# A change to a kernel

A Trainium2 kernel in Tile for eight cores. Each change is traced through the code before it is run; then its result is given, and at the end why.

## The inputs

From the reference program:

~~~python
D_MODEL = 2048
BATCH = 1
SEQ = 256
DEPTH = 2
HEAD_DIM = 128
HA = 8
GA = 2
RA = HA // GA
HB = 8
WIN = 128
BLK = 128
GRID_W = 64
NA_KH = 8
NA_KW = 16
ROT_DIM = HEAD_DIM // 4
ROPE_THETA = 500000.0
D_FF = 5632
CONV_W = 3
EPS = 1e-6
NEG_INF = -1e30
QA_W = HA * HEAD_DIM
KA_W = GA * HEAD_DIM
QB_W = HB * HEAD_DIM
IN_SIZES = (QA_W, KA_W, KA_W, QB_W, QB_W, QB_W, D_MODEL, D_MODEL)
IN_COLS = QA_W + 2 * KA_W + 3 * QB_W + 2 * D_MODEL
kernel_name = "hybrid_window_gqa_neighbourhood_convffn_adaln"
_drawn_inputs = setup_float32
def setup_float32(seed: int = 0) -> dict:
    key = jax.random.key(0)
    ks = jax.random.split(key, 22)
    def nrm(k, shape, scale):
        return jax.random.normal(k, shape, jnp.float32) * scale
    L, D = DEPTH, D_MODEL
    return {
        "x": nrm(ks[0], (BATCH, SEQ, D), 1.0),
        "c": nrm(ks[1], (BATCH, D), 1.0),
        "ada_w": nrm(ks[2], (L, D, 6 * D), 0.5 * D ** -0.5),
        "ada_b": nrm(ks[3], (L, 6 * D), 0.02),
        "norm_mix": 1.0 + nrm(ks[4], (L, D), 0.05),
        "norm_ffn": 1.0 + nrm(ks[5], (L, D), 0.05),
        "w_in": nrm(ks[6], (L, D, IN_COLS), D ** -0.5),
        "qn_a": 1.0 + nrm(ks[7], (L, HEAD_DIM), 0.05),
        "kn_a": 1.0 + nrm(ks[8], (L, HEAD_DIM), 0.05),
        "qn_b": 1.0 + nrm(ks[9], (L, HEAD_DIM), 0.05),
        "kn_b": 1.0 + nrm(ks[10], (L, HEAD_DIM), 0.05),
        "sink_a": nrm(ks[11], (L, HA), 1.0),
        "rel_bias_b": nrm(ks[12], (L, HB, 2 * NA_KH - 1, 2 * NA_KW - 1), 0.5),
        "w_proj_a": nrm(ks[13], (L, QA_W, D), QA_W ** -0.5),
        "w_proj_b": nrm(ks[14], (L, QB_W, D), QB_W ** -0.5),
        "w_out": nrm(ks[15], (L, D, D), D ** -0.5),
        "w_up": nrm(ks[16], (L, D, 2 * D_FF), D ** -0.5),
        "conv_w": nrm(ks[17], (L, CONV_W, 2 * D_FF), CONV_W ** -0.5),
        "conv_b": nrm(ks[18], (L, 2 * D_FF), 0.02),
        "w_down": nrm(ks[19], (L, D_FF, D), D_FF ** -0.5),
    }
def setup_float32(seed=0):
    import zlib
    import numpy as np
    out = dict(_drawn_inputs(seed))
    spreads = {}
    factors = {'norm_mix': 8.0,
     'qn_a': 8.0,
     'kn_a': 8.0,
     'qn_b': 8.0,
     'kn_b': 8.0,
     'sink_a': 8.0,
     'conv_b': 7.016}
    for name, (base, spread) in spreads.items():
        noise = np.random.default_rng([zlib.crc32(name.encode()), seed]).standard_normal(out[name].shape)
        drawn = base * np.exp(spread * noise) if base else spread * noise
        out[name] = __import__('jax').numpy.asarray(drawn.astype(out[name].dtype))
    for name, factor in factors.items():
        out[name] = (out[name] * factor).astype(out[name].dtype)
    return out
def setup_inputs():
    return {k: jnp.asarray(v).astype(jnp.bfloat16) for k, v in setup_float32(0).items()}
~~~

## The kernel

This version passes the check below. Parts that the changes do not touch are left out, as marked.

~~~python
from collections import deque
from contextlib import ExitStack
import ml_dtypes
import numpy as np
import concourse.bass as bass
import concourse.tile as tile
from concourse import mybir
A = mybir.AluOpType
AF = mybir.ActivationFunctionType
F32 = mybir.dt.float32
F32R = mybir.dt.float32r
F16 = mybir.dt.float16
U16 = mybir.dt.uint16
BF = mybir.dt.bfloat16
X = mybir.AxisListType.X
ENG = mybir.EngineType
ALL = [list(range(8))]
EPS = 1e-6
NEG = -1e30
FF = 5632
FC = 704
HALF = ((0, 128), (128, 128))
def input_shard_spec():
    c8 = ("core_a", "core_b", "hbm")
    return {
        "norm_mix": (None, c8),
        "norm_ffn": (None, c8),
        "w_proj_a": (None, None, c8),
        "w_proj_b": (None, None, c8),
        "w_out": (None, None, c8),
        "w_down": (None, c8, None),
    }
# ... lines 33 to 55 left out
    flag = np.zeros((2, 128, 2))
# ... lines 57 to 62 left out
def kernel(tc, ins, outs):
# ... lines 64 to 72 left out
    V = nc.vector
    with tc.sbuf_pool(name="const", bufs=1) as cp, tc.sbuf_pool(name="wts", bufs=1) as wp, \
            tc.sbuf_pool(name="work", bufs=1) as sp, tc.psum_pool(name="ps", bufs=1) as pp, \
            tc.tile_pool(name="dr", bufs=1, space=bass.MemoryType.DRAM) as dp, \
            tc.manual_schedule():
        def bank(tag="a", bufs=5):
            return pp.tile([128, 512], F32, name="pt_" + tag, tag=tag, bufs=bufs)
        def small():
            return bank("s", 2)
        def work(shape, dt, tag, bufs=2):
            return sp.tile(list(shape), dt, name=tag, tag=tag, bufs=bufs)
        def const(shape, dt, name):
            return cp.tile(list(shape), dt, name=name)
        dmas = []
        depth = [8]
        def load(dst, src):
            d = nc.sync.dma_start(out=dst, in_=src)
            if len(dmas) >= depth[0]:
                tc.add_manual_dep(d.ins, dmas[-depth[0]].ins.name,
                                  mybir.DependencyInfo(mybir.DependencyClass.Sync, mybir.DependencyReason.DATA),
                                  reason="queue depth")
            dmas.append(d)
        def ring(shape):
            return wp.tile(list(shape), BF, name="ring", tag="ring", bufs=12)
        fillers = deque()
        def fill(n):
            while n > 0 and fillers:
                try:
                    next(fillers[0])
                    n -= 1
                except StopIteration:
                    fillers.popleft()
        def drain(g):
            while g in fillers:
                fill(1)
        def filler(g):
            fillers.append(g)
            return g
# ... lines 111 to 117 left out
        flag = const([128, 2], F32, "flag")
        maskt = work([128, 512], BF, "PT", 2)
        snk = const([1, 4], BF, "snk")
        tabpad = work([15, 4, 128], BF, "P", 2)
        tabd = dp.tile([15, 4, 128], BF, name="tabd")
        xb = work([128, 2, 256], BF, "P", 2)
        def ada_tile():
            return wp.tile([128, 8, 256], BF, name="ada", tag="ada", bufs=4)
        D = nc.scalar.dma_start
        D(out=rc16[:], in_=ins["c"][0].rearrange("(k p) -> k p", p=128))
        D(out=cb[:], in_=nc.inline_tensor(b_np, name="tab_b")[:, :])
# ... lines 129 to 135 left out
        def ada_load(l, parts):
            for part in parts:
                for h in range(2):
                    w = ada_tile()
                    for q in range(2):
                        k0 = 8 * h + 4 * q
                        load(w[:, 4 * q:4 * q + 4, :],
                             ins["ada_w"][l][128 * k0:128 * k0 + 512, bass.ds(pid * 256 + part * 2048, 256)].rearrange(
                                 "(k p) c -> p k c", p=128))
                    adaw[l, part, h] = w
        ada_load(0, (1, 0))
        D(out=cf[:], in_=nc.inline_tensor(f_np, name="tab_f")[:, :])
# ... lines 148 to 150 left out
        D(out=r256[12:14, :], in_=ins["norm_mix"][:, :])
        D(out=r256[14:16, :], in_=ins["norm_ffn"][:, :])
# ... lines 153 to 168 left out
        ps = small()
# ... lines 170 to 185 left out
        def small_loads():
            for i, n in enumerate(("qn_a", "kn_a", "qn_b", "kn_b")):
                D(out=r128[2 * i:2 * i + 2, :], in_=ins[n][:, :])
            D(out=flag[:], in_=nc.inline_tensor(flag_np, name="tab_flag")[bass.ds(apid // 4, 1)].rearrange("o p f -> (o p) f"))
            D(out=xb[:], in_=ins["x"][0, :, bass.ds(apid * 256, 256)].rearrange("(t p) c -> p t c", p=128))
            for l in range(2):
                D(out=tabpad[:, 2 * l:2 * l + 2, 48:79],
                  in_=ins["rel_bias_b"][l, bass.ds((apid % 4) * 2, 2)].rearrange("h r c -> r h c"))
            D(out=snk[:].rearrange("o (l h) -> o l h", l=2),
              in_=ins["sink_a"][:, bass.ds((apid % 4) * 2, 2)].unsqueeze(0))
            D(out=trig[:].rearrange("p a t -> p (a t)"),
              in_=nc.inline_tensor(trig_np, name="tab_trig")[bass.ds(apid // 4, 1)].rearrange("o p f -> (o p) f"))
            D(out=maskt[:], in_=nc.inline_tensor(mask_np, name="tab_mask")[bass.ds(apid // 4, 1)].rearrange("o p f -> (o p) f"))
            for l in range(2):
                D(out=r704[3 * l:3 * l + 3],
                  in_=ins["conv_w"][l].rearrange("t (h c) -> t h c", h=2)[:, :, bass.ds(apid * FC, FC)])
            D(out=r704[6:8], in_=ins["conv_b"][:, :].rearrange("l (h c) -> l h c", h=2)[:, :, bass.ds(apid * FC, FC)])
        def bias_loads():
            nc.gpsimd.dma_start(out=tabd[:], in_=tabpad[:])
            for i in range(4):
                for rt in range(4):
                    src = bass.AP(tabd.tensor, tabd[:].offset + (4 + rt) * 512 + 128 * i, [[1, 64], [512, 4], [1, 64]])
                    D(out=brev[64 * (rt % 2):64 * (rt % 2) + 64, i, rt // 2, :].rearrange("p (i c) -> p i c", i=4), in_=src)
        small_loads()
        def bcast(ps, off, col, blocks):
            o = off
            for b, m in enumerate(blocks):
                if m == 1:
                    mm(ps[:, o:o + 1], ones[0:1, :], col[0:1, b:b + 1], start=True, stop=True)
                else:
                    dg = work([128, 128], F32, "diag")
                    V.tensor_scalar(dg[0:m, 0:m], ident[0:m, 0:m], col[0:m, b:b + 1], None, A.mult)
                    mm(ps[:, o:o + m], ones[0:m, :], dg[0:m, 0:m], start=True, stop=True)
                o += m
        pre = work([128, 256], F32, "pre")
        xT = work([128, 2, 256], F32, "xT")
        g1all = const([128, 8, 4], F32, "g1all")
        def modcol(l):
            if l not in mods:
                mods[l] = work([128, 6, 2], F32, "mod")
            return mods[l]
        def ada_gen(l, *parts):
            mod = modcol(l)
            s = bank("ada", 1)
            n = 0
            for z, part in enumerate(parts):
# ... lines 232 to 245 left out
        def gfac(l, part, base):
            g = work([128, 2], F32, "gfac")
            V.tensor_scalar(g[:], modcol(l)[:, part, :], 1.0, None, A.add)
            V.tensor_tensor(g[:], g[:], p256[:, :, base + l], A.mult)
            return g
        class Exchange:
            count = 0
            def __init__(self, dsts):
                self.es = ExitStack()
                self.dsts = dsts
                self.cc = self.es.enter_context(tc.collective(
                    replica_groups=ALL, shared_outs=[d[:] for d in dsts], sems=len(dsts),
                    stream=("even", "odd")[Exchange.count % 2]))
                Exchange.count += 1
                self.left = len(dsts)
            def send(self, i, src, pattern="R p f -> S p R f", how="repeat"):
                d = self.dsts[i]
                inc = self.cc.remote_dma_broadcast_einops(d[:], src, remote_sem=self.cc.sems[i], **{how: pattern})
                self.cc.wait_inc(self.cc.sems[i], inc, acquire=[d[:]])
                self.left -= 1
                if not self.left:
                    self.es.close()
                return d
# ... lines 269 to 273 left out
        ps = small()
# ... lines 275 to 302 left out
        brev = work([128, 4, 2, 256], BF, "ag", 5)
        koff = [((ppid + 6) // 8) * ((ppid * -1 + 11) // 8), (ppid + 6) // 8]
        def load_kc(dst, src, nk):
            for h in range(0, nk, 4):
                load(dst[:, h:h + 4, :], src[128 * h:128 * h + 512].rearrange("(k p) c -> p k c", p=128))
        def load_layer(l):
            w = {}
            f, r4 = pid // 4, pid % 4
            W = ins["w_in"][l]
            offs = dict(q=pid * 256 + f * 512, k=f * 1536 + f * r4 * 256 + 1024, v=f * 2304 + f * r4 * 256 + 1280,
                        ga=pid * 256 + 4608, gb=pid * 256 + 6656)
            def win(n):
                w[n] = ring([128, 16, 256])
                load_kc(w[n], W[:, bass.ds(offs[n], 256)], 16)
# ... lines 317 to 359 left out
            w["dn"] = dn
            return w
        def norm_dsts():
            return [work([128, 8, 258], F16, "ag", 5), work([128, 8, 256], F16, "ag", 5), work([8, 256], F32, "rows", 2)]
        class Norm:
            def __init__(self, x, g, sh, xc, first):
                self.x, self.g, self.sh, self.xc, self.first = x, g, sh, xc, first
                self.sq, self.msgs = [], []
            def make(self, t):
                msg = work([128, 2, 129 - t], F16, "msg", 2)
                for j in range(2):
                    V.scalar_tensor_tensor(msg[:, j, 1 - t:129 - t], self.x[:, j, 128 * t:128 * t + 128], self.g[:, j:j + 1],
                                           pre[:, 128 * t:128 * t + 128], A.mult, A.mult)
                    if t == 0:
                        V.tensor_copy(msg[:, j, 0:1], self.sh[:, j:j + 1])
                sq = work([128, 2, 128], F32R, "w1", 6)
                act(sq[:], self.x[:, :, 128 * t:128 * t + 128], AF.Square)
                self.sq.append(sq)
                self.msgs.append(msg)
            def send(self, t):
                self.xc.send(self.first + t, self.msgs[t][:].rearrange("p j t -> p (j t)"))
            def row(self):
                s = small()
                for t in range(2):
                    for j in range(2):
                        mm(s[0:1, 128 * t:128 * t + 128], onesr[:, 0:1], self.sq[t][:, j, :], start=t == 0 and j == 0,
                           stop=t == 1 and j == 1)
                row = work([1, 256], F32, "row", 1)
                V.scalar_tensor_tensor(row[:], s[0:1, 0:256], 256 * EPS, pre2[:], A.add, A.mult)
                self.xc.send(self.first + 2, row[:], "R p f -> S (R p) f")
        def recv_post(rows):
            s = small()
            mm(s[:, 0:256], ones[0:8, :], rows[:], start=True, stop=True)
            post = work([128, 256], F32, "post", 2)
            act(post[:], s[:, 0:256], AF.Ln, scale=1.0 / 2048)
            act(post[:], post[:], AF.Exp, scale=-0.5)
            return post
        def next_pre(post):
            npre, npre2 = work([128, 256], F32, "pre"), work([1, 256], F32, "pre2")
            V.tensor_tensor(npre[:], post[:], pre[:], A.mult)
            V.tensor_scalar(npre[:], npre[:], 1.0, None, A.min)
            V.tensor_tensor(npre2[:], npre[0:1, :], npre[0:1, :], A.mult)
            return npre, npre2
        def half_mm(ps, wt, c0, R, t, k):
            if t == 0:
                mm(ps[:, 0:129], wt[:, k, c0:c0 + 128], R[0][:, k // 2, 129 * (k % 2):129 * (k % 2) + 129], start=k == 0, stop=False)
            else:
                mm(ps[:, 129:257], wt[:, k, c0:c0 + 128], R[1][:, k // 2, 128 * (k % 2):128 * (k % 2) + 128], start=False,
                   stop=k == 15)
        def rec(ps, post, dst):
            V.tensor_tensor(dst, ps[:, 1:257], post[:], A.mult)
            c = work([128, 1], F32, "ccol", 8)
            V.tensor_copy(c[:], ps[:, 0:1])
            return c
        post = None
        R = None
        for l in range(2):
            if l == 0:
                w = load_layer(0)
            if l == 0:
                H = work([128, 16, 256], F16, "H", 2)
                HL = work([128, 16, 256], F16, "H", 2)
            def proj(wt, j, ps):
                for k in range(16):
                    if l == 0:
                        mm(ps[:, 1:257], wt[:, k, 128 * j:128 * j + 128], H[:, k, :], start=k == 0, stop=k == 15)
                    else:
                        for t in range(2):
                            half_mm(ps, wt, 128 * j, R, t, k)
                    yield
            v = work([128, 2, 256], F16, "v", 1)
            G = [work([128, 2, 256], F16, "gate%d" % j, 1) for j in range(2)]
            def v_gen():
                vT = work([128, 2, 256], F16, "P", 2)
                for i in range(2):
                    ps = bank()
                    yield from proj(w["v"], i, ps)
                    if l:
                        y = work([128, 256], F32, "w1", 6)
                        c = rec(ps, post, y[:])
                        act(vT[:, i, :], y[:], AF.Identity, bias=c[:])
                    else:
                        V.tensor_copy(vT[:, i, :], ps[:, 1:257])
                    yield
                yield
                ps = bank()
                for kt in range(2):
                    for i in range(2):
                        mm(ps[:, 256 * kt + 128 * i:256 * kt + 128 * i + 128], vT[:, i, 128 * kt:128 * kt + 128], ident16[:],
                           start=True, stop=True)
                V.tensor_copy(v[:].rearrange("p t c -> p (t c)"), ps[:])
                yield
            def gate_gen(j, b):
                ps = bank()
                yield from proj(w[("ga", "gb")[b]], j, ps)
                e = work([128, 256], F32, "w1", 6)
                if l:
                    V.tensor_tensor(e[:], ps[:, 1:257], post[:], A.mult)
                    c = work([128, 1], F32, "ccol", 8)
                    V.tensor_scalar(c[:], ps[:, 0:1], -1.0, None, A.mult)
                    act(e[:], e[:], AF.Exp, scale=-1.0, bias=c[:])
                else:
                    act(e[:], ps[:, 1:257], AF.Exp, scale=-1.0)
                act(e[:], e[:], AF.Ln, bias=1.0)
                act(G[j][:, b, :], e[:], AF.Exp, scale=-1.0)
                yield
            class Chain:
                def __init__(self, c, bks):
                    self.c, self.bks = c, bks
                def start(self):
                    g = qkg[:, self.c:self.c + 1]
                    self.sq = work([128, 512], F32R, "w2", 4)
                    self.qg = work([128, 512], F32, "qn", 2)
                    if l == 0:
                        act(self.sq[:], self.bks[0][:], AF.Square)
                        act(self.qg[:], self.bks[0][:], AF.Identity, scale=g)
                    else:
                        qf = work([128, 512], F32, "w2", 4)
                        cs_ = []
                        for i in range(2):
                            cs_.append(rec(self.bks[i], post, qf[:, 256 * i:256 * i + 256]))
                        cg = []
                        for i in range(2):
                            x_ = work([128, 1], F32, "ccol", 8)
                            V.tensor_tensor(x_[:], cs_[i][:], g, A.mult)
                            cg.append(x_)
                        for i in range(2):
                            z = slice(256 * i, 256 * i + 256)
                            act(self.sq[:, z], qf[:, z], AF.Square, bias=cs_[i][:])
                        for i in range(2):
                            z = slice(256 * i, 256 * i + 256)
                            act(self.qg[:, z], qf[:, z], AF.Identity, scale=g, bias=cg[i][:])
                def mid(self):
                    self.ss, self.s3 = small(), small()
                    mm(self.ss[:], onesr[:], self.sq[:], start=True, stop=True)
                    mm(self.s3[0:32, :], rot, self.qg[0:32, :], start=True, stop=True)
                def fin(self):
                    rr = work([128, 512], F32, "w2", 4)
                    act(rr[:], self.ss[:], AF.Ln, bias=epsc[:], scale=1.0 / 128)
                    act(rr[:], rr[:], AF.Exp, scale=-0.5)
                    qg = self.qg
                    q3 = qg[0:32].rearrange("p (h t) -> p h t", h=2)
                    t = work([32, 2, 256], F32, "w2", 4)
                    bc = lambda a: a.unsqueeze(1).broadcast_to([32, 2, 256])
                    V.tensor_tensor(q3, q3, bc(trig[:, 0, :]), A.mult)
                    V.tensor_tensor(t[:], self.s3[0:32].rearrange("p (h t) -> p h t", h=2), bc(trig[:, 1, :]), A.mult)
                    V.tensor_tensor(q3, q3, t[:], A.add)
                    qh = work([128, 512], F16, "qh", 2)
                    ql = None
                    if l == 0:
                        ql = work([128, 512], F16, "ql", 2)
                        V.tensor_tensor(qg[:], qg[:], rr[:], A.mult)
                        act(qh[:], qg[:], AF.Copy)
                        V.tensor_tensor(ql[:], qg[:], qh[:], A.subtract)
                    else:
                        V.tensor_tensor(qh[:], qg[:], rr[:], A.mult)
                    return qh, ql
            fill_order = [v_gen()] + ([ada_gen(0, 3)] if l == 0 else []) + [gate_gen(j, b) for b in range(2) for j in range(2)] + \
                [ada_gen(l, 4)]
            vg, gg = fill_order[0], fill_order[-5:-1]
            if l == 0:
                Kb, Qb = bank(), bank()
                def qk_mm(bk, wt, k):
                    for i in range(2):
                        for s_, src in enumerate((H, HL)):
                            mm(bk[:, 256 * i:256 * i + 256], wt[:, k, 128 * i:128 * i + 128], src[:, k, :],
                               start=k == 0 and i == 0 and s_ == 0, stop=k == 15 and i == 1 and s_ == 1)
                for k in range(16):
                    h32 = work([128, 256], F32, "w1", 6)
                    act(h32[:], xn[k // 4][:, k % 4, :], AF.Identity, bias=g1all[:, k // 2, 2 + k % 2:3 + k % 2],
                        scale=g1all[:, k // 2, k % 2:k % 2 + 1])
                    V.tensor_copy(H[:, k, :], h32[:])
                    V.tensor_tensor(HL[:, k, :], h32[:], H[:, k, :], A.subtract)
                    qk_mm(Kb, w["k"], k)
                bias_loads()
                ps = small()
                mm(ps[:, 0:8], r128[:], identb[0:8, 0:8], start=True, stop=True)
                mm(ps[:, 8:12], onesb[0:1, :], snk[:], start=True, stop=True)
                pc = const([128, 12], F32, "pc")
                V.tensor_copy(pc[:], ps[:, 0:12])
                qkg = const([128, 4], F32, "qkg")
                V.tensor_scalar(qkg[:], pc[:, 0:4], flag[:, 0:1], None, A.mult)
                V.scalar_tensor_tensor(qkg[:], pc[:, 4:8], flag[:, 1:2], qkg[:], A.mult, A.add)
                V.tensor_scalar(qkg[:, 0:2], qkg[:, 0:2], float(128 ** -0.5), None, A.mult)
                chk, chq = Chain(2, [Kb]), Chain(0, [Qb])
                chk.start()
# ... lines 546 to 553 left out
                    filler(g)
                kh, kl = chk.fin()
                chq.start()
                fill(8)
                chq.mid()
                snkc = const([128, 4], F32, "snkc")
                nflag = const([128, 1], F32, "nflag")
                cw = const([128, 11, 8], F32, "cw")
                qh, ql = chq.fin()
                V.tensor_scalar(nflag[:], flag[:, 1:2], NEG, None, A.mult)
                V.tensor_scalar(snkc[:], pc[:, 8:12], flag[:, 0:1], nflag[:], A.mult, A.add)
                bmask = const([128, 4, 2, 256], BF, "bmask")
                for i in range(4):
                    V.scalar_tensor_tensor(bmask[:, i].rearrange("p t k -> p (t k)"), brev[:, i].rearrange("p t k -> p (t k)"),
                                           flag[:, 1:2], maskt[:], A.mult, A.add)
                drain(vg)
                ps = small()
                for i in range(4):
# ... lines 572 to 575 left out
                mm(ps[:, 80:88], r704[:, 1, 576:704], identb[0:8, 0:8], start=True, stop=True)
                mm(ps[:, 88:96], r704[:, 1, 448:576], identb[0:8, 0:8], start=True, stop=True)
                mm(ps[0:64, 72:80], r704[:, 0, 640:704], identb[0:8, 0:8], start=True, stop=True)
                cwf = cw[:].rearrange("p a b -> p (a b)")
                psx = bank()
                for j in range(2):
                    for t in range(2):
                        mm(psx[:, 256 * j + 128 * t:256 * j + 128 * t + 128], xb[:, t, 128 * j:128 * j + 128], identb,
                           start=True, stop=True)
                act(xT[:].rearrange("p j t -> p (j t)"), psx[:], AF.Copy)
                V.tensor_copy(cwf[:, 0:72], ps[:, 0:72])
                V.tensor_copy(cwf[:, 80:88], ps[:, 80:88])
                V.tensor_copy(cwf[0:64, 72:80], ps[0:64, 72:80])
                V.tensor_copy(cwf[64:128, 72:80], ps[64:128, 88:96])
            else:
                bks = [bank() for _ in range(4)]
                for t in range(2):
                    for i in range(4):
                        for k in range(16):
                            half_mm(bks[i], w["kq"[i // 2]], 128 * (i % 2), R, t, k)
                        if t == 1 and i == 1:
                            post = recv_post(R[2])
                            chk, chq = Chain(3, bks[0:2]), Chain(1, bks[2:4])
                            chk.start()
                chk.mid()
                for g in fill_order:
                    filler(g)
                chq.start()
                fill(10)
                kh, kl = chk.fin()
                chq.mid()
                fill(8)
                qh, ql = chq.fin()
                pre, pre2 = next_pre(post)
                drain(vg)
                fill(6)
            prods = [(qh, kh)] if l else [(qh, kh), (qh, kl), (ql, kh)]
            def scores(t):
                S = bank()
                for i in range(2):
                    dst = S[:, 256 * i:256 * i + 256]
                    mm(dst, revb, bmask[:, 2 * l + i, 1 - t, :], start=True, stop=False)
                    for z, (a_, b_) in enumerate(prods):
                        mm(dst, a_[:, 256 * i + 128 * t:256 * i + 128 * t + 128], b_[:, bass.ds(koff[i] * 256, 256)],
                           start=False, stop=z == len(prods) - 1)
                m = work([128, 2], F32, "mx")
                V.tensor_reduce(m[:], S[:].rearrange("p (t k) -> p t k", t=2), X, A.max)
                V.tensor_tensor(m[:], m[:], snkc[:, 2 * l:2 * l + 2], A.max)
                nm = work([128, 2], F32, "nm")
                V.tensor_scalar(nm[:], m[:], -1.0, None, A.mult)
                es = work([128, 2], F32, "es")
                V.tensor_tensor(es[:], snkc[:, 2 * l:2 * l + 2], m[:], A.subtract)
                sm = work([128, 2], F32, "sm")
                P = work([128, 512], F16, "P")
                for i in range(2):
                    act(P[:, 256 * i:256 * i + 256], S[:, 256 * i:256 * i + 256], AF.Exp, bias=nm[:, i:i + 1],
                        accum_out=sm[:, i:i + 1])
                act(es[:], es[:], AF.Exp)
                V.tensor_tensor(sm[:], sm[:], es[:], A.add)
                V.reciprocal(sm[:], sm[:])
                for i in range(2):
                    V.tensor_scalar(P[:, 256 * i:256 * i + 256], P[:, 256 * i:256 * i + 256], sm[:, i:i + 1], None, A.mult)
                return P
            def transp(P):
                ps = bank()
                for i in range(2):
                    for kt in range(2):
                        c = 256 * i + 128 * kt
                        mm(ps[:, c:c + 128], P[:, c:c + 128], ident16[:], start=True, stop=True)
                PT = work([128, 512], F16, "PT", 2)
                V.tensor_copy(PT[:], ps[:])
                return PT
            xo = Exchange([work([128, 8, 256], F16, "ag", 5) for _ in range(2)])
            def attend(PT, t):
                ps = bank()
                for i in range(2):
                    for kt in range(2):
                        mm(ps[:, 128 * i:128 * i + 128], v[:, kt, bass.ds(koff[i] * 128, 128)],
                           PT[:, 256 * i + 128 * kt:256 * i + 128 * kt + 128], start=kt == 0, stop=kt == 1)
                o = work([128, 256], F16, "snd", 2)
                V.tensor_copy(o[:], ps[:, 0:256])
                return xo.send(t, o[:])
            P0 = scores(0)
            fill(4)
            P1 = scores(1)
            fill(14)
            T0 = transp(P0)
            fill(6)
            O = [attend(T0, 0)]
            T1 = transp(P1)
            fill(6)
            O.append(attend(T1, 1))
            for g in gg:
                drain(g)
            M = []
            xm = Exchange([work([128, 8, 256], F16, "ag", 5) for _ in range(2)])
            for t in range(2):
                m = work([128, 2, 128], F16, "snd", 2)
                for j in range(2):
                    ps = bank()
                    for b in range(2):
                        for q in range(8):
                            mm(ps[:, 128 * b:128 * b + 128], w["pr"][:, 8 * b + q, 128 * j:128 * j + 128],
                               O[t][:, 4 * b + q // 2, 128 * (q % 2):128 * (q % 2) + 128], start=q == 0, stop=q == 7)
                    y = work([128, 2, 128], F32, "w1", 6)
                    V.tensor_tensor(y[:], ps[:, 0:256].rearrange("p (b t) -> p b t", b=2), G[j][:, :, 128 * t:128 * t + 128],
                                    A.mult)
                    V.tensor_tensor(m[:, j, :], y[:, 0, :], y[:, 1, :], A.add)
                M.append(xm.send(t, m[:].rearrange("p j t -> p (j t)")))
            fill(1000)
            g2 = gfac(l, 4, 14)
            x1 = work([128, 2, 256], F32, "xT")
            RF = norm_dsts()
            xh = Exchange(RF)
            nm_ = Norm(x1, g2, modcol(l)[:, 3, :], xh, 0)
            for t, (t0, n) in enumerate(HALF):
                ps = bank()
                for k in range(16):
                    for j in range(2):
# ... lines 695 to 697 left out
                for j in range(2):
                    V.scalar_tensor_tensor(x1[:, j, t0:t0 + n], ps[:, 128 * j:128 * j + 128], modcol(l)[:, 2, j:j + 1],
                                           xT[:, j, t0:t0 + n], A.mult, A.add)
                nm_.make(t)
                nm_.send(t)
            filler(ada_gen(l, 5))
            fill(1000)
            nm_.row()
            aT = work([128, 6, 256], BF, "aT", 1)
            def unit(ps):
                y = work([128, 256], F32, "w1", 6)
                return y, rec(ps, post, y[:])
            def shift(u):
                act(u[0][:], u[0][:], AF.Identity, bias=u[1][:])
            def conv1(u, ch, d):
                act(d, u[0][:], AF.Identity, bias=cw[:, ch, 6 + l:7 + l], scale=cw[:, ch, 3 * l + 1:3 * l + 2])
            def conv2(u, ch, d):
                V.scalar_tensor_tensor(d[:, 1:256], u[0][:, 0:255], cw[:, ch, 3 * l:3 * l + 1], d[:, 1:256], A.mult, A.add)
                V.scalar_tensor_tensor(d[:, 0:255], u[0][:, 1:256], cw[:, ch, 3 * l + 2:3 * l + 3], d[:, 0:255], A.mult, A.add)
            def silu(src, m):
                sg = work([128, 256], F32, "w1", 6)
                act(sg[0:m], src, AF.Exp, scale=-1.0)
                act(sg[0:m], sg[0:m], AF.Ln, bias=1.0)
                act(sg[0:m], sg[0:m], AF.Exp, scale=-1.0)
                return sg
            def gated(us, i):
                cv = work([128, 2, 256], F32, "w2", 4)
                for h in range(2):
                    shift(us[h])
                    conv1(us[h], 2 * i + h, cv[:, h, :])
                for h in range(2):
                    conv2(us[h], 2 * i + h, cv[:, h, :])
                sg = silu(cv[:, 0, :], 128)
                V.tensor_tensor(cv[:, 1, :], cv[:, 0, :], cv[:, 1, :], A.mult)
                V.tensor_tensor(aT[:, i, :], sg[:], cv[:, 1, :], A.mult)
            def up_mm(ps, wt, c0, t):
                for k in range(16):
                    half_mm(ps, wt, c0, RF, t, k)
            bks = [bank() for _ in range(4)]
            for t in range(2):
                for i, ps in enumerate(bks):
                    up_mm(ps, w["up"][i % 2], 128 * (i // 2), t)
            post = recv_post(RF[2])
            us = [unit(ps) for ps in bks]
            for i in range(2):
                gated(us[2 * i:2 * i + 2], i)
            for i in range(2):
                us = []
                for h in range(2):
                    ps = bank()
                    for t in range(2):
                        up_mm(ps, w["up"][2 + h], 128 * i, t)
                    us.append(unit(ps))
                gated(us, 2 + i)
            class Pair:
                def __getitem__(self, ix):
                    return w["up"][4 + ix[1] // 8][ix[0], ix[1] % 8, ix[2]]
            def last(q):
                ps = bank()
                for t in range(2):
                    up_mm(ps, Pair(), 128 * q, t)
                u = unit(ps)
                d = work([128, 2, 256], F32, "w2", 4)
                shift(u)
                conv1(u, 8 + q, d[:, 0, :])
                conv2(u, 8 + q, d[:, 0, :])
                return d
            da = last(0)
            sa = silu(da[:, 0, :], 128)
            db = last(1)
            sb = silu(db[0:64, 0, :], 64)
            V.tensor_tensor(sa[:], sa[:], da[:, 0, :], A.mult)
            vt = work([128, 256], F32, "w1", 6)
            V.tensor_copy(vt[0:64], db[64:128, 0, :])
            V.tensor_tensor(sb[0:64], sb[0:64], db[0:64, 0, :], A.mult)
            dc = last(2)
            V.tensor_copy(vt[64:128], dc[0:64, 0, :])
            V.tensor_copy(dc[0:64, 1, :], dc[64:128, 0, :])
            V.tensor_tensor(aT[:, 4, :], sa[:], vt[:], A.mult)
            V.tensor_tensor(aT[0:64, 5, :], sb[0:64], dc[0:64, 1, :], A.mult)
            pre, pre2 = next_pre(post)
            x2 = work([128, 2, 256], F32, "xT")
            E = [work([128, 8, 256], BF, "ag", 5) for _ in range(2)]
            if l == 0:
                nxt = norm_dsts()
            else:
                nxt = [work([128, 8, 256], BF, "ag", 5) for _ in range(2)]
            xe = Exchange(E + nxt)
            Dall = work([128, 2, 8, 256], BF, "H", 2)
            def down(t):
                def part(ps, r, ks):
                    for k in ks:
                        m = 128 if k < 5 else 64
                        for j in range(2):
                            mm(ps[:, 128 * j:128 * j + 128], w["dn"][k][0:m, 256 * r + 128 * j:256 * r + 128 * j + 128],
                               aT[0:m, k, 128 * t:128 * t + 128], start=k == 0 and j == 0, stop=k == 5 and j == 1)
                    if ks[-1] == 5:
                        if r % 2:
                            act(Dall[:, t, r, :], ps[:, 0:256], AF.Copy)
                        else:
                            V.tensor_copy(Dall[:, t, r, :], ps[:, 0:256])
# ... lines 799 to 855 left out
~~~

## The check

Each version is built for the chip and then run in the instruction-level simulator with its race detector on. The run must end, and the outputs must be finite and agree with the reference within bounds. A version can fail by a data race, a semaphore race, a deadlock, NaN or inf, wrong values, a read of memory that it has not written, or a refusal by the build. The simulator fills memory that was never written with NaN and refuses most reads of bytes that still belong to an earlier tile. Tile gives a tile its slot at its first write; tiles of one tag take their slots in the order in which the code first writes them, while other ready work may be reordered; a deadlock over slots is found when the kernel is built.

## Change 1, to the kernel above

~~~diff
--- before.py
+++ after.py
@@ -205,7 +205,7 @@
             for i in range(4):
                 for rt in range(4):
                     src = bass.AP(tabd.tensor, tabd[:].offset + (4 + rt) * 512 + 128 * i, [[1, 64], [512, 4], [1, 64]])
-                    D(out=brev[64 * (rt % 2):64 * (rt % 2) + 64, i, rt // 2, :].rearrange("p (i c) -> p i c", i=4), in_=src)
+                    nc.gpsimd.dma_start(out=brev[64 * (rt % 2):64 * (rt % 2) + 64, i, rt // 2, :].rearrange("p (i c) -> p i c", i=4), in_=src)
         small_loads()
         def bcast(ps, off, col, blocks):
             o = off
@@ -213,7 +213,7 @@
                 if m == 1:
                     mm(ps[:, o:o + 1], ones[0:1, :], col[0:1, b:b + 1], start=True, stop=True)
                 else:
-                    dg = work([128, 128], F32, "diag")
+                    dg = work([128, 128], F32, "snd", 2)
                     V.tensor_scalar(dg[0:m, 0:m], ident[0:m, 0:m], col[0:m, b:b + 1], None, A.mult)
                     mm(ps[:, o:o + m], ones[0:m, :], dg[0:m, 0:m], start=True, stop=True)
                 o += m
@@ -372,7 +372,7 @@
                                            pre[:, 128 * t:128 * t + 128], A.mult, A.mult)
                     if t == 0:
                         V.tensor_copy(msg[:, j, 0:1], self.sh[:, j:j + 1])
-                sq = work([128, 2, 128], F32R, "w1", 6)
+                sq = work([128, 2, 128], F32R, "w1", 4)
                 act(sq[:], self.x[:, :, 128 * t:128 * t + 128], AF.Square)
                 self.sq.append(sq)
                 self.msgs.append(msg)
@@ -429,30 +429,29 @@
                     yield
             v = work([128, 2, 256], F16, "v", 1)
             G = [work([128, 2, 256], F16, "gate%d" % j, 1) for j in range(2)]
+            vT = work([128, 2, 256], F16, "P", 2)
             def v_gen():
-                vT = work([128, 2, 256], F16, "P", 2)
                 for i in range(2):
                     ps = bank()
                     yield from proj(w["v"], i, ps)
                     if l:
-                        y = work([128, 256], F32, "w1", 6)
+                        y = work([128, 256], F32, "w1", 4)
                         c = rec(ps, post, y[:])
                         act(vT[:, i, :], y[:], AF.Identity, bias=c[:])
                     else:
                         V.tensor_copy(vT[:, i, :], ps[:, 1:257])
                     yield
-                yield
+            def v_turn():
                 ps = bank()
                 for kt in range(2):
                     for i in range(2):
                         mm(ps[:, 256 * kt + 128 * i:256 * kt + 128 * i + 128], vT[:, i, 128 * kt:128 * kt + 128], ident16[:],
                            start=True, stop=True)
-                V.tensor_copy(v[:].rearrange("p t c -> p (t c)"), ps[:])
-                yield
+                act(v[:].rearrange("p t c -> p (t c)"), ps[:], AF.Copy)
             def gate_gen(j, b):
                 ps = bank()
                 yield from proj(w[("ga", "gb")[b]], j, ps)
-                e = work([128, 256], F32, "w1", 6)
+                e = work([128, 256], F32, "w1", 4)
                 if l:
                     V.tensor_tensor(e[:], ps[:, 1:257], post[:], A.mult)
                     c = work([128, 1], F32, "ccol", 8)
@@ -468,13 +467,13 @@
                     self.c, self.bks = c, bks
                 def start(self):
                     g = qkg[:, self.c:self.c + 1]
-                    self.sq = work([128, 512], F32R, "w2", 4)
+                    self.sq = work([128, 512], F32R, "w2", 3)
                     self.qg = work([128, 512], F32, "qn", 2)
                     if l == 0:
                         act(self.sq[:], self.bks[0][:], AF.Square)
                         act(self.qg[:], self.bks[0][:], AF.Identity, scale=g)
                     else:
-                        qf = work([128, 512], F32, "w2", 4)
+                        qf = work([128, 512], F32, "w2", 3)
                         cs_ = []
                         for i in range(2):
                             cs_.append(rec(self.bks[i], post, qf[:, 256 * i:256 * i + 256]))
@@ -494,12 +493,12 @@
                     mm(self.ss[:], onesr[:], self.sq[:], start=True, stop=True)
                     mm(self.s3[0:32, :], rot, self.qg[0:32, :], start=True, stop=True)
                 def fin(self):
-                    rr = work([128, 512], F32, "w2", 4)
+                    rr = work([128, 512], F32, "w2", 3)
                     act(rr[:], self.ss[:], AF.Ln, bias=epsc[:], scale=1.0 / 128)
                     act(rr[:], rr[:], AF.Exp, scale=-0.5)
                     qg = self.qg
                     q3 = qg[0:32].rearrange("p (h t) -> p h t", h=2)
-                    t = work([32, 2, 256], F32, "w2", 4)
+                    t = work([32, 2, 256], F32, "w2", 3)
                     bc = lambda a: a.unsqueeze(1).broadcast_to([32, 2, 256])
                     V.tensor_tensor(q3, q3, bc(trig[:, 0, :]), A.mult)
                     V.tensor_tensor(t[:], self.s3[0:32].rearrange("p (h t) -> p h t", h=2), bc(trig[:, 1, :]), A.mult)
@@ -525,7 +524,7 @@
                             mm(bk[:, 256 * i:256 * i + 256], wt[:, k, 128 * i:128 * i + 128], src[:, k, :],
                                start=k == 0 and i == 0 and s_ == 0, stop=k == 15 and i == 1 and s_ == 1)
                 for k in range(16):
-                    h32 = work([128, 256], F32, "w1", 6)
+                    h32 = work([128, 256], F32, "w1", 4)
                     act(h32[:], xn[k // 4][:, k % 4, :], AF.Identity, bias=g1all[:, k // 2, 2 + k % 2:3 + k % 2],
                         scale=g1all[:, k // 2, k % 2:k % 2 + 1])
                     V.tensor_copy(H[:, k, :], h32[:])
@@ -554,18 +553,23 @@
                     filler(g)
                 kh, kl = chk.fin()
                 chq.start()
+                bmask = const([128, 4, 2, 256], BF, "bmask")
+                for i in range(4):
+                    nc.gpsimd.tensor_scalar(bmask[:, i].rearrange("p t k -> p (t k)"), brev[:, i].rearrange("p t k -> p (t k)"),
+                                            flag[:, 1:2], None, A.mult)
+                    nc.gpsimd.tensor_tensor(bmask[:, i].rearrange("p t k -> p (t k)"), bmask[:, i].rearrange("p t k -> p (t k)"),
+                                            maskt[:], A.add)
                 fill(8)
                 chq.mid()
+                fill(9)
                 snkc = const([128, 4], F32, "snkc")
                 nflag = const([128, 1], F32, "nflag")
-                cw = const([128, 11, 8], F32, "cw")
+                cw = const([128, 11, 10], F32, "cw")
                 qh, ql = chq.fin()
                 V.tensor_scalar(nflag[:], flag[:, 1:2], NEG, None, A.mult)
                 V.tensor_scalar(snkc[:], pc[:, 8:12], flag[:, 0:1], nflag[:], A.mult, A.add)
-                bmask = const([128, 4, 2, 256], BF, "bmask")
-                for i in range(4):
-                    V.scalar_tensor_tensor(bmask[:, i].rearrange("p t k -> p (t k)"), brev[:, i].rearrange("p t k -> p (t k)"),
-                                           flag[:, 1:2], maskt[:], A.mult, A.add)
+                fill(9)
+                drain(vg)
                 drain(vg)
                 ps = small()
                 for i in range(4):
@@ -576,17 +580,21 @@
                 mm(ps[:, 80:88], r704[:, 1, 576:704], identb[0:8, 0:8], start=True, stop=True)
                 mm(ps[:, 88:96], r704[:, 1, 448:576], identb[0:8, 0:8], start=True, stop=True)
                 mm(ps[0:64, 72:80], r704[:, 0, 640:704], identb[0:8, 0:8], start=True, stop=True)
-                cwf = cw[:].rearrange("p a b -> p (a b)")
                 psx = bank()
                 for j in range(2):
                     for t in range(2):
                         mm(psx[:, 256 * j + 128 * t:256 * j + 128 * t + 128], xb[:, t, 128 * j:128 * j + 128], identb,
                            start=True, stop=True)
                 act(xT[:].rearrange("p j t -> p (j t)"), psx[:], AF.Copy)
-                V.tensor_copy(cwf[:, 0:72], ps[:, 0:72])
-                V.tensor_copy(cwf[:, 80:88], ps[:, 80:88])
-                V.tensor_copy(cwf[0:64, 72:80], ps[0:64, 72:80])
-                V.tensor_copy(cwf[64:128, 72:80], ps[64:128, 88:96])
+                psv = ps[:, 0:96].rearrange("p (a b) -> p a b", b=8)
+                V.tensor_copy(cw[:, 0:9, 0:8], psv[:, 0:9, :])
+                V.tensor_copy(cw[:, 10, 0:8], psv[:, 10, :])
+                V.tensor_copy(cw[0:64, 9, 0:8], psv[0:64, 9, :])
+                V.tensor_copy(cw[64:128, 9, 0:8], psv[64:128, 11, :])
+                for z in range(2):
+                    wsum = cw[:, :, 8 + z]
+                    V.tensor_tensor(wsum, cw[:, :, 3 * z], cw[:, :, 3 * z + 1], A.add)
+                    V.tensor_tensor(wsum, wsum, cw[:, :, 3 * z + 2], A.add)
             else:
                 bks = [bank() for _ in range(4)]
                 for t in range(2):
@@ -606,9 +614,9 @@
                 chq.mid()
                 fill(8)
                 qh, ql = chq.fin()
+                drain(vg)
+                fill(9)
                 pre, pre2 = next_pre(post)
-                drain(vg)
-                fill(6)
             prods = [(qh, kh)] if l else [(qh, kh), (qh, kl), (ql, kh)]
             def scores(t):
                 S = bank()
@@ -658,7 +666,8 @@
             P0 = scores(0)
             fill(4)
             P1 = scores(1)
-            fill(14)
+            fill(18)
+            v_turn()
             T0 = transp(P0)
             fill(6)
             O = [attend(T0, 0)]
@@ -677,7 +686,7 @@
                         for q in range(8):
                             mm(ps[:, 128 * b:128 * b + 128], w["pr"][:, 8 * b + q, 128 * j:128 * j + 128],
                                O[t][:, 4 * b + q // 2, 128 * (q % 2):128 * (q % 2) + 128], start=q == 0, stop=q == 7)
-                    y = work([128, 2, 128], F32, "w1", 6)
+                    y = work([128, 2, 128], F32, "w1", 4)
                     V.tensor_tensor(y[:], ps[:, 0:256].rearrange("p (b t) -> p b t", b=2), G[j][:, :, 128 * t:128 * t + 128],
                                     A.mult)
                     V.tensor_tensor(m[:, j, :], y[:, 0, :], y[:, 1, :], A.add)
@@ -704,32 +713,29 @@
             fill(1000)
             nm_.row()
             aT = work([128, 6, 256], BF, "aT", 1)
-            def unit(ps):
-                y = work([128, 256], F32, "w1", 6)
-                return y, rec(ps, post, y[:])
-            def shift(u):
-                act(u[0][:], u[0][:], AF.Identity, bias=u[1][:])
-            def conv1(u, ch, d):
-                act(d, u[0][:], AF.Identity, bias=cw[:, ch, 6 + l:7 + l], scale=cw[:, ch, 3 * l + 1:3 * l + 2])
-            def conv2(u, ch, d):
-                V.scalar_tensor_tensor(d[:, 1:256], u[0][:, 0:255], cw[:, ch, 3 * l:3 * l + 1], d[:, 1:256], A.mult, A.add)
-                V.scalar_tensor_tensor(d[:, 0:255], u[0][:, 1:256], cw[:, ch, 3 * l + 2:3 * l + 3], d[:, 0:255], A.mult, A.add)
+            def unit(ps, ch):
+                u = work([128, 258], F32, "u", 4)
+                V.tensor_tensor(u[:, 1:257], ps[:, 1:257], post[:], A.mult)
+                V.tensor_scalar(u[:, 0:258:257], ps[:, 0:1].broadcast_to([128, 2]), -1.0, None, A.mult)
+                b = work([128, 1], F32, "ccol", 8)
+                V.scalar_tensor_tensor(b[:], ps[:, 0:1], cw[:, ch, 8 + l:9 + l], cw[:, ch, 6 + l:7 + l], A.mult, A.add)
+                d = work([128, 256], F32, ("qh", "ql", "P", "PT")[ch % 4], 2)
+                act(d[:], u[:, 1:257], AF.Identity, bias=b[:], scale=cw[:, ch, 3 * l + 1:3 * l + 2])
+                return u, ch, d
+            def taps(x_):
+                u, ch, d = x_
+                V.scalar_tensor_tensor(d[:], u[:, 0:256], cw[:, ch, 3 * l:3 * l + 1], d[:], A.mult, A.add)
+                V.scalar_tensor_tensor(d[:], u[:, 2:258], cw[:, ch, 3 * l + 2:3 * l + 3], d[:], A.mult, A.add)
+                return d
             def silu(src, m):
-                sg = work([128, 256], F32, "w1", 6)
+                sg = work([128, 256], F32, "w1", 4)
                 act(sg[0:m], src, AF.Exp, scale=-1.0)
                 act(sg[0:m], sg[0:m], AF.Ln, bias=1.0)
                 act(sg[0:m], sg[0:m], AF.Exp, scale=-1.0)
                 return sg
-            def gated(us, i):
-                cv = work([128, 2, 256], F32, "w2", 4)
-                for h in range(2):
-                    shift(us[h])
-                    conv1(us[h], 2 * i + h, cv[:, h, :])
-                for h in range(2):
-                    conv2(us[h], 2 * i + h, cv[:, h, :])
-                sg = silu(cv[:, 0, :], 128)
-                V.tensor_tensor(cv[:, 1, :], cv[:, 0, :], cv[:, 1, :], A.mult)
-                V.tensor_tensor(aT[:, i, :], sg[:], cv[:, 1, :], A.mult)
+            def gate(sg, dg, dv, i):
+                V.tensor_tensor(dg[:], dg[:], dv[:], A.mult)
+                V.tensor_tensor(aT[:, i, :], sg[:], dg[:], A.mult)
             def up_mm(ps, wt, c0, t):
                 for k in range(16):
                     half_mm(ps, wt, c0, RF, t, k)
@@ -738,43 +744,49 @@
                 for i, ps in enumerate(bks):
                     up_mm(ps, w["up"][i % 2], 128 * (i // 2), t)
             post = recv_post(RF[2])
-            us = [unit(ps) for ps in bks]
-            for i in range(2):
-                gated(us[2 * i:2 * i + 2], i)
-            for i in range(2):
-                us = []
-                for h in range(2):
-                    ps = bank()
-                    for t in range(2):
-                        up_mm(ps, w["up"][2 + h], 128 * i, t)
-                    us.append(unit(ps))
-                gated(us, 2 + i)
+            us = [unit(ps, i) for i, ps in enumerate(bks)]
             class Pair:
                 def __getitem__(self, ix):
                     return w["up"][4 + ix[1] // 8][ix[0], ix[1] % 8, ix[2]]
-            def last(q):
+            def tile_mm(q):
                 ps = bank()
+                wt, c0 = (w["up"][2 + q % 2], 128 * (q // 2)) if q < 4 else (Pair(), 128 * (q - 4))
                 for t in range(2):
-                    up_mm(ps, Pair(), 128 * q, t)
-                u = unit(ps)
-                d = work([128, 2, 256], F32, "w2", 4)
-                shift(u)
-                conv1(u, 8 + q, d[:, 0, :])
-                conv2(u, 8 + q, d[:, 0, :])
-                return d
-            da = last(0)
-            sa = silu(da[:, 0, :], 128)
-            db = last(1)
-            sb = silu(db[0:64, 0, :], 64)
-            V.tensor_tensor(sa[:], sa[:], da[:, 0, :], A.mult)
-            vt = work([128, 256], F32, "w1", 6)
-            V.tensor_copy(vt[0:64], db[64:128, 0, :])
-            V.tensor_tensor(sb[0:64], sb[0:64], db[0:64, 0, :], A.mult)
-            dc = last(2)
-            V.tensor_copy(vt[64:128], dc[0:64, 0, :])
-            V.tensor_copy(dc[0:64, 1, :], dc[64:128, 0, :])
+                    up_mm(ps, wt, c0, t)
+                return unit(ps, 4 + q)
+            def pair(us, i):
+                dg = taps(us[0])
+                sg = silu(dg[:], 128)
+                dv = taps(us[1])
+                return lambda: gate(sg, dg, dv, i)
+            us += [tile_mm(0)]
+            done = pair(us[0:2], 0)
+            us += [tile_mm(1)]
+            nxt_ = pair(us[2:4], 1)
+            done()
+            us += [tile_mm(2)]
+            nxt_()
+            done = pair(us[4:6], 2)
+            us += [tile_mm(3)]
+            done()
+            us += [tile_mm(4)]
+            done = pair(us[6:8], 3)
+            us += [tile_mm(5)]
+            da = taps(us[8])
+            sa = silu(da[:], 128)
+            done()
+            us += [tile_mm(6)]
+            db = taps(us[9])
+            sb = silu(db[0:64, :], 64)
+            V.tensor_tensor(sa[:], sa[:], da[:], A.mult)
+            vt = work([128, 256], F32, "w1", 4)
+            V.tensor_copy(vt[0:64], db[64:128, :])
+            dc = taps(us[10])
+            V.tensor_tensor(sb[0:64], sb[0:64], db[0:64, :], A.mult)
+            V.tensor_copy(vt[64:128], dc[0:64, :])
+            V.tensor_copy(db[0:64, :], dc[64:128, :])
             V.tensor_tensor(aT[:, 4, :], sa[:], vt[:], A.mult)
-            V.tensor_tensor(aT[0:64, 5, :], sb[0:64], dc[0:64, 1, :], A.mult)
+            V.tensor_tensor(aT[0:64, 5, :], sb[0:64], db[0:64, :], A.mult)
             pre, pre2 = next_pre(post)
             x2 = work([128, 2, 256], F32, "xT")
             E = [work([128, 8, 256], BF, "ag", 5) for _ in range(2)]
~~~

### Trace

1. Hunks in order.
 - `bias_loads`: 16 DMAs into `brev` move from the scalar queue to gpsimd.
 - `bcast`: `dg` moves from tag `diag` to `snd` (512 B per slot in both uses).
 - `w1` drops from 6 to 4 slots and `w2` from 4 to 3.
 - `vT` is hoisted out of `v_gen`. Its transpose becomes `v_turn()`, called after `scores(1)`.
 - `bmask` is built by two gpsimd instructions per `i`, earlier than before.
 - `cw` grows to `[128, 11, 10]`, with sums of taps in columns 8 and 9.
 - Fill counts change, and `next_pre` moves behind `drain(vg)`.
 - The conv section is rewritten with tag `u` (4 slots of 258 F32) and `d` tiles on `qh`, `ql`, `P`, `PT`. The gate multiplications are delayed through closures.

2. `brev` and `bmask`. The writer of `tabd` is `nc.gpsimd.dma_start(out=tabd[:], in_=tabpad[:])`, and the 16 loads read it from the same engine. The Trainium skill's DMA page says that two DMAs on one engine are not ordered, and that the completion semaphore must be waited for. Both sides name the tile `tabd` (`tabd.tensor` in the AP), as the passing kernel does across queues, and Tile generates that wait from the tile accesses. Each load is 64 partitions by 4 runs of 64 bf16, plain and without a cast, so it is legal for either issuer.

3. Operands of the gpsimd arithmetic are `brev`, `flag`, `maskt` and `bmask`, all SBUF tiles, so the bar on PSUM for GpSimd is met. The second instruction reads the `bmask` partitions that the first wrote; each Q7 core reads only its own 16 partitions. Does the split round twice? `flag[:, 1:2]` is used as a selector; if it is 0 or 1, as the selector use indicates, `brev * flag` is exact in bf16 and the add rounds once, as before. `table` construction is partly left out. `maskt` was loaded in `small_loads`, and its slot is first needed again by `PT` in `transp`, after `scores` has consumed `bmask`.

4. Tag `P` has 2 slots. First writes in layer 0 ahead of the conv section are `tabpad`, `xb`, `vT`, `P0`, `P1`. `vT` takes the slot of `tabpad`, read by the `tabd` DMA. `P0` takes that of `xb`, read by the `psx` matmuls before `scores(0)`. `P1` then needs the slot of `vT`, whose last readers are the matmuls of `v_turn`, later in the code. Is this a cycle? `P1` is first written by ScalarE; the readers of `vT` are TensorE instructions. They need `vT` complete, which `drain(vg)` ensures before `scores(0)`, and a bank.

5. Banks of tag `a` (5 slots), layer 1: `bks` 0 to 3, `v0`, `v1`, `g0`, `S0`, `S1`, `g1`, then `v_turn`. `v_gen` yields 34 times. `drain(vg)` takes one step of the first gate, `fill(9)` brings it to 10, `fill(4)` to 14, and `fill(18)` finishes its 17 and gives 15 to the second. Live before `v_turn` are `g0`, `S1`, `g1`: three. Another slot is that of `v1`, already read into `vT`. So `v_turn` does not wait for the stalled exponentials of `P1`.

6. Layer 0 has `ada_gen(0, 3)` ahead of the gates (left out, on its own bank tag `ada`). From `fill(4)` and `fill(18)` at most two gates open around `S0` and `S1`, so `v_turn` still has a fifth bank. TensorE goes through `v_turn`, `vT` is released, and ScalarE writes `P1`. The step 4 loop is open. `transp(P0)` comes after `v_turn` and needs only `P0` and a bank freed along that same path.

7. `w2` at 3 slots, layer 1: `sq_k`, `qf_k`, `sq_q`, `qf_q`, `rr_k`, `t_k`. `qf_q` reuses `sq_k`, read in `chk.mid()`. `rr_k` reuses `qf_k`. `t_k` can use `qf_q`, whose readers are the ScalarE activations of `chq.start()`. If it took `sq_q` instead, the reader is the first matmul of `chq.mid()`, whose `small()` slot is freed by the `Ln` of `chk.fin()`, not by `t_k`. It proceeds on either choice.

8. `w1` at 4: the two `sq` of `Norm` are held until `row()`. In the tail `sa`, `sb`, `vt` are live together, after the pending `sg` of pair 3 is released by `done()`. At most two `sg` overlap elsewhere. Four suffice.

9. Tag `u` has 4 slots. `us = [unit(ps, i) for ...]` writes `u0` to `u3`. Then `us += [tile_mm(0)]` writes a fifth, `u4`, before `pair(us[0:2], 0)` issues `taps(us[0])`, the last reader of `u0`. Both the write of `u4` and `taps(u0)` are VectorE instructions. If VectorE's stream kept the code order here, `u4` would wait on an instruction behind it: a deadlock.

10. Test of step 9 against the slot rule: only first writes within one tag keep the code's order, and other ready work may be reordered. `taps(u0)` writes `d0` in place, a tile already first written by `act(d[:], u[:, 1:257], ...)`, and reads `u0` and `cw`. It depends on nothing from `u4`. So it is ready while `u4` lacks a slot, may be placed ahead, and frees the slot. How far `tc.manual_schedule()` restricts this is not shown; it remains the main risk. From `tile_mm(1)` on, live `u` tiles are 2, 3, 4, 5: four.

11. Slots of `d`: channel 4 is the second `qh`-tag tile of the section, 8 the third. `d8` is written in `tile_mm(4)`, after the first `done()` released `d0`. `d9` and `d10` follow the releases of `d1` and `d2` in the same manner. Each is 1024 B, equal to the 512 F16 of those tags.

12. Values. `u` holds `ps*post` without `c`; its two edge columns hold `-c` (`0:258:257` gives indices 0 and 257). The bias is `c*(w0+w1+w2)+conv_b`. An edge tap contributes `w*(-c)`, cancelling the `w*c` in the sum, so the padding equals zero as before. `ps[:, 0:1]` is the only PSUM input in each VectorE instruction here. In `cw`, channels 0 to 8, 10 and both halves of 9 are written before `wsum` reads them.

13. Tail: `sb*db` is formed before `db[0:64]` is overwritten by `dc[64:128]`. `vt` takes its upper half from `dc[0:64]`. These match the old products for `aT[:, 4]` and `aT[0:64, 5]`.

14. Space: `diag` -1024 at two slots, `w1` -2048, `w2` -2048, `u` +4224 and `cw` +96 bytes: no growth.

15. Weighing: no value, read or race fault was found. The riskiest new access is the first write of `u4` in `unit`, closed by `taps(us[0])` being ready independently of it. A slot deadlock at build is the alternative. The forecast is a pass, with low confidence.

Verdict before the run: it passes the check (chance of passing: 54 in 100).

### Result

The version deadlocked.

~~~text
concourse.bass_interp.DeadlockException: Deadlock detected!
Tile ada_2177 (needed by I-2178, InstDMACopy from kernel.py::89) is waiting for a slot of tag 'ada' (without tag= or offset=, a tile's tag is its name) of pool 'wts' (bufs=4); all of that tag's slots are held by ada_443, ada_446, ada_449, ada_452.
Tile ag_1841 (needed by I-1843, InstRemoteDMABroadcastHostgenTriggerAnt from kernel.py::256) is waiting for a slot of tag 'ag' (without tag= or offset=, a tile's tag is its name) of pool 'work' (bufs=5); all of that tag's slots are held by ag_1189, ag_1190, ag_1838, ag_1839, ag_1840.
Tile u_1523 (needed by I-1524, InstTensorTensor from kernel.py::718) is waiting for a slot of tag 'u' (without tag= or offset=, a tile's tag is its name) of pool 'work' (bufs=4); all of that tag's slots are held by u_1462, u_1469, u_1476, u_1483.
Tile pt_a_1728 (needed by I-1729, InstMatmult from kernel.py::405) is waiting for a slot of tag 'a' of pool 'ps' (bufs=5); all of that tag's slots are held by pt_a_1490, pt_a_1538, pt_a_1588, pt_a_1638, pt_a_1680.
If the tiles on a line above must be live at the same time, raise bufs= for their tag or give some of them another tag.
Core 0, ins I-1525, InstTensorScalarPtr from kernel.py::719 deadlocked waiting for instruction I-1524, InstTensorTensor from kernel.py::718 to complete in instruction I-1525
Core 0, ins I-1527, InstTensorScalarPtr from kernel.py::721 deadlocked waiting for instruction I-1524, InstTensorTensor from kernel.py::718 to start in instruction I-1527
Core 0, ins I-1527, InstTensorScalarPtr from kernel.py::721 deadlocked waiting for instruction I-1525, InstTensorScalarPtr from kernel.py::719 to start in instruction I-1527
Core 0, ins I-1529, InstActivation from kernel.py::723 deadlocked waiting for instruction I-1527, InstTensorScalarPtr from kernel.py::721 to complete in instruction I-1529
[cut]
~~~

## Trying a fix

Step 9 found it. `u_1523` is `u4`, held out by `u_1462`, `u_1469`, `u_1476`, `u_1483` (`u0` to `u3`); I-1524 is its first VectorE write. The waits on `ada`, `ag` and `a` follow. `taps(us[0])` must precede `tile_mm(0)`; swapping them needs no fifth slot.

~~~diff
--- before.py
+++ after.py
@@ -760,6 +760,6 @@
                 dv = taps(us[1])
                 return lambda: gate(sg, dg, dv, i)
+            done = pair(us[0:2], 0)
             us += [tile_mm(0)]
-            done = pair(us[0:2], 0)
             us += [tile_mm(1)]
             nxt_ = pair(us[2:4], 1)
~~~

Both `u0` and `u1` are read for the last time before `u4` is written, so live `u` tiles fall to two, then climb to 2, 3, 4, 5 at `tile_mm(1)`: four slots suffice. Space is unchanged. `d8`, `d9` and `d10` still follow the gates that release their slots. In layer 1, `v_turn` meets `g0`, `S1` and `g1`, so a bank is free while `P1` waits for `vT`. Left-out tail lines and numeric bounds remain the risk. Chance of passing: 82 in 100.

The patched version passed the check.

The run confirms that the swap removes the deadlock; the patched version was not run on a chip. It cures the fault: `taps(us[0])` and `taps(us[1])` release two slots before `u4` is written. It gives up the place of `unit(ps, 4)` ahead of those taps, so the bank of `tile_mm(0)` is emptied behind them on VectorE. By count, no later `tile_mm` call needs a fifth `u` slot. That `ag` and `ada` also follow from this stall is likely, since it rests partly on left-out lines.

## Why change 1 failed

A first write waiting for a slot holds back later instructions of its engine under `tc.manual_schedule()`. The two runs show this for these lines: their versions differ only in the order of two calls. Before change 1 there was no `u` tag: `unit` took one of 6 `w1` slots, and each `gated` call stood before the next `unit` tiles were made.

On a chip. The build stops while the instructions are being ordered, so no program exists and nothing reaches a chip.

The trace in hindsight. Step 9 set out the exact cycle, and step 10 dropped it with "It depends on nothing from `u4`. So it is ready while `u4` lacks a slot, may be placed ahead". It assumed that ready VectorE work would be hoisted past the blocked first write, although it noted itself that the effect of `tc.manual_schedule()` was not shown. That call is printed in the `with` header, and the hand-placed `fill(n)` counts and delayed `done()` closures suggest that the written order is the issue order. Step 15 named the right access and closed it with the same readiness argument. The `u` counts of step 10 from `tile_mm(1)` on are right, but the failing version never got there; in the patched version they hold. Step 12 misnames an operand: the first `tensor_tensor` of `unit` reads `ps[:, 1:257]`, not `ps[:, 0:1]`, though each VectorE instruction there still has a single PSUM input. Step 7 lists `w2` in the order of the `work` calls, but in layer 1 `qf` is first written by `rec`, before the `Square` into `sq`. The order is therefore `qf_k`, `sq_k`, `qf_q`, `sq_q`, `rr_k`, `t_k`, and `qf_q` takes the third slot instead of that of `sq_k`. Three slots still suffice.

To carry over. When a rewrite under `tc.manual_schedule()` pipelines tiles of a tag, count at each first write the earlier tiles of that tag whose last use stands later in code order. If they fill all `bufs=` slots, and those last uses stand behind the write on its engine or wait for work that does, expect a deadlock rather than a reordering.
